# A change to a kernel

A Trainium2 kernel in Tile. Each change is traced through the code before it is run; then its result is given, and at the end why.

## The inputs

From the reference program:

~~~python
D_MODEL = 1024
BATCH = 1
SEQ = 1024
DEPTH = 2
DEC_BATCH = 8
DEC_SEQ = 16
PAST_LEN = 512
CHUNK = 64
EXPAND = 2
D_INNER = EXPAND * D_MODEL
SGU_CHUNK = 128
SGU_GROUPS = 8
SGU_GROUP_DIM = D_INNER // SGU_GROUPS
MLSTM_HEADS = 4
MLSTM_HEAD_DIM = D_INNER // MLSTM_HEADS
QKV_BLOCK = 4
QKV_NBLK = D_INNER // QKV_BLOCK
CONV_W = 4
N_MIXERS = 2
N_A = (DEPTH + 1) // 2
N_B = DEPTH // 2
RMS_EPS = 1e-6
LN_EPS = 1e-5
kernel_name = "chunk_sgu_mlstm_hybrid_step"
_drawn_inputs = setup_inputs
def setup_inputs(seed: int = 0) -> dict:
    key = jax.random.key(seed)
    ks = jax.random.split(key, 32)
    E, H, DH, D = D_INNER, MLSTM_HEADS, MLSTM_HEAD_DIM, D_MODEL
    def nrm(k, shape, scale):
        return scale * jax.random.normal(k, shape, jnp.float32)
    f_bias = jnp.broadcast_to(jnp.linspace(3.0, 6.0, H, dtype=jnp.float32), (N_B, H))
    b_gates = jnp.concatenate([nrm(ks[20], (N_B, H), 0.1), f_bias + nrm(ks[21], (N_B, H), 0.1)], axis=-1)
    return {
        'x_prompt': nrm(ks[0], (BATCH, SEQ, D), 1.0),
        'x_sample': nrm(ks[1], (DEC_BATCH, DEC_SEQ, D), 1.0),
        'state_mlstm_C': nrm(ks[2], (N_B, DEC_BATCH, H, DH, DH), 0.05),
        'state_mlstm_n': nrm(ks[3], (N_B, DEC_BATCH, H, DH), 0.1),
        'state_mlstm_m': nrm(ks[4], (N_B, DEC_BATCH, H), 1.0),
        'state_mlstm_conv': nrm(ks[5], (N_B, DEC_BATCH, CONV_W - 1, E), 1.0),
        'norm_g': 1.0 + nrm(ks[6], (DEPTH, D), 0.05),
        'final_norm_g': 1.0 + nrm(ks[7], (D,), 0.05),
        'a_w_in': nrm(ks[8], (N_A, D, 3 * E), D ** -0.5),
        'a_ln_g': 1.0 + nrm(ks[9], (N_A, E), 0.05),
        'a_ln_b': nrm(ks[10], (N_A, E), 0.02),
        'a_w_s': nrm(ks[11], (N_A, SGU_GROUPS, SGU_CHUNK, SGU_CHUNK), 0.5 * SGU_CHUNK ** -0.5),
        'a_b_s': 1.0 + nrm(ks[12], (N_A, SGU_GROUPS, SGU_CHUNK), 0.1),
        'a_w_out': nrm(ks[13], (N_A, E, D), E ** -0.5),
        'b_w_in': nrm(ks[14], (N_B, D, 2 * E), D ** -0.5),
        'b_conv_w': nrm(ks[15], (N_B, CONV_W, E), CONV_W ** -0.5),
        'b_conv_b': nrm(ks[16], (N_B, E), 0.02),
        'b_wq': nrm(ks[17], (N_B, QKV_NBLK, QKV_BLOCK, QKV_BLOCK), QKV_BLOCK ** -0.5),
        'b_wk': nrm(ks[18], (N_B, QKV_NBLK, QKV_BLOCK, QKV_BLOCK), QKV_BLOCK ** -0.5),
        'b_wv': nrm(ks[19], (N_B, QKV_NBLK, QKV_BLOCK, QKV_BLOCK), QKV_BLOCK ** -0.5),
        'b_w_gates': nrm(ks[22], (N_B, 3 * E, 2 * H), (3 * E) ** -0.5),
        'b_b_gates': b_gates,
        'b_hnorm_g': 1.0 + nrm(ks[23], (N_B, E), 0.05),
        'b_skip': 1.0 + nrm(ks[24], (N_B, E), 0.05),
        'b_w_out': nrm(ks[25], (N_B, E, D), E ** -0.5),
    }
def setup_inputs(seed=0):
    import zlib
    import numpy as np
    out = dict(_drawn_inputs(seed))
    spreads = {}
    factors = {'a_ln_b': 2.862, 'b_skip': 3.909, 'b_hnorm_g': 3.61}
    for name, (base, spread) in spreads.items():
        noise = np.random.default_rng([zlib.crc32(name.encode()), seed]).standard_normal(out[name].shape)
        drawn = base * np.exp(spread * noise) if base else spread * noise
        out[name] = __import__('jax').numpy.asarray(drawn.astype(out[name].dtype))
    for name, factor in factors.items():
        out[name] = (out[name] * factor).astype(out[name].dtype)
    return out
~~~

## The kernel

This version passes the check below. Parts that the changes do not touch are left out, as marked.

~~~python
from contextlib import ExitStack
import concourse.bass as bass
import concourse.tile as tile
from concourse import mybir
from concourse.masks import make_identity
from concourse._compat import with_exitstack
F32 = mybir.dt.float32
F32R = mybir.dt.float32r
AF = mybir.ActivationFunctionType
ALU = mybir.AluOpType
PSUM = bass.MemoryType.PSUM
DRAM = bass.MemoryType.DRAM
P = 128
D = 1024
E = 2048
NT = 9
NB = 3
BT = 384
KD = D // P
NF = E // P
H = 4
DH = 512
DC = DH // P
SB = 8
SL = 16
VA = 258
# ... lines 27 to 31 left out
def trunk_kernel(ctx: ExitStack, tc: tile.TileContext, ins: dict, outs: list):
    nc = tc.nc
    V, A, G, T, S = nc.vector, nc.scalar, nc.gpsimd, nc.tensor, nc.sync
    (y_p, y_s, sgu_v, C_p, n_p, m_p, conv_p, C_s, n_s, m_s, conv_s) = outs
    const = ctx.enter_context(tc.tile_pool(name="const", bufs=1))
    dram = ctx.enter_context(tc.tile_pool(name="dram", bufs=1, space=DRAM))
    res_stack = ctx.enter_context(ExitStack())
    res = res_stack.enter_context(tc.tile_pool(name="res", bufs=1, side="right"))
    wp = ctx.enter_context(tc.tile_pool(name="wp", bufs=6))
    rawp = ctx.enter_context(tc.tile_pool(name="rawp", bufs=4))
    small = ctx.enter_context(tc.tile_pool(name="small", bufs=4))
    def f32(ap):
        return ap.bitcast(F32)
    def split(hi, lo, src, lo_eng=None):
        A.copy(out=hi, in_=src)
        (lo_eng or V).tensor_tensor(out=lo, in0=src, in1=f32(hi), op=ALU.subtract)
    ident = const.tile([P, P], F32, name="ident")
# ... lines 49 to 57 left out
    ov = ones.rearrange("p (b j) -> p b j", b=SB)
    G.affine_select(out=bv, in_=ov, pattern=[[-SL, SB], [0, SL]], compare_op=ALU.is_ge,
                    fill=0.0, base=0, channel_multiplier=1)
    G.affine_select(out=bv, in_=bv, pattern=[[SL, SB], [0, SL]], compare_op=ALU.is_ge,
                    fill=0.0, base=SL - 1, channel_multiplier=-1)
    blk8 = const.tile([P, SB], F32, name="blk8")
    V.tensor_copy(out=blk8, in_=bv[:, :, 0])
    m_pr = const.tile([P, P], F32, name="m_pr")
    G.affine_select(out=m_pr, in_=zeros, pattern=[[1, P]], compare_op=ALU.is_ge,
                    fill=NEG, base=0, channel_multiplier=-1)
    m_sa = const.tile([P, P], F32, name="m_sa")
    msv = m_sa.rearrange("p (b j) -> p b j", b=SB)
    mpv = m_pr.rearrange("p (b j) -> p b j", b=SB)
    G.affine_select(out=msv, in_=mpv, pattern=[[-SL, SB], [0, SL]], compare_op=ALU.is_ge,
                    fill=NEG, base=0, channel_multiplier=1)
    G.affine_select(out=msv, in_=msv, pattern=[[SL, SB], [0, SL]], compare_op=ALU.is_ge,
                    fill=NEG, base=SL - 1, channel_multiplier=-1)
    rep16 = const.tile([SL, P], F32, name="rep16")
    V.tensor_copy(out=rep16.rearrange("p (b j) -> p b j", b=SB),
                  in_=ident[:SL, :SL].unsqueeze(1).to_broadcast([SL, SB, SL]))
    rep4 = const.tile([32, P], F32, name="rep4")
    V.tensor_copy(out=rep4.rearrange("p (n i) -> p n i", i=4),
                  in_=ident[:32, :32].unsqueeze(2).to_broadcast([32, 32, 4]))
    bdm = const.tile([P, 32, 4], F32, name="bdm")
    G.affine_select(out=bdm, in_=ones.rearrange("p (n o) -> p n o", o=4),
                    pattern=[[-4, 32], [0, 4]], compare_op=ALU.is_ge,
                    fill=0.0, base=0, channel_multiplier=1)
    G.affine_select(out=bdm, in_=bdm, pattern=[[4, 32], [0, 4]], compare_op=ALU.is_ge,
                    fill=0.0, base=3, channel_multiplier=-1)
    sel16 = const.tile([16, 8], F32, name="sel16")
    V.tensor_tensor(out=sel16, in0=ident[:16, 0:8], in1=ident[:16, 8:16], op=ALU.add)
    def alloc_x1(pool):
        return [pool.tile([P, D], F32, name=f"x1_{n}") for n in range(NT)]
    x1 = alloc_x1(res)
    def rows(n, pr, sa):
# ... lines 93 to 100 stand in the diff
    vb_d = [dram.tile([NT * P, DH], F32, name=f"vb_d{h}") for h in range(H)]
    sk_d = [dram.tile([DH, NT * P], F32, name=f"sk_d{h}") for h in range(H)]
    z_d = [dram.tile([DH, NT * P], F32, name=f"z_d{h}") for h in range(H)]
# ... lines 104 to 123 stand in the diff
    def rms_scale(n, junk):
        ss = small.tile([P, 1], F32, name="ss")
        A.activation(out=junk, in_=x1[n], func=AF.Square, scale=1.0 / 32.0, accum_out=ss)
        r = small.tile([P, 1], F32, name="rr")
        rsqrt_to(r, ss, RMS_EPS)
        return r
    def load_gB(vec):
        g = wp.tile([P, D], F32, name="w")
        S.dma_start(out=g, in_=vec.partition_broadcast(P))
# ... lines 133 to 139 stand in the diff
        V.scalar_tensor_tensor(out=xs, in0=x1[n], scalar=r, in1=gB, op0=ALU.mult, op1=ALU.mult)
        b, j = divmod(n, 3)
        for hf in range(2):
            tp = ps.tile([P, 4, P], F32, name="b")
            for k in range(4):
                T.transpose(tp[:, k], xs[:, (hf * 4 + k) * P:(hf * 4 + k + 1) * P], ident)
            ks = slice(hf * 4, hf * 4 + 4)
            split(xh[b][:, ks, j * P:(j + 1) * P], xl[b][:, ks, j * P:(j + 1) * P], tp)
# ... lines 148 to 153 stand in the diff
    for i, nm in enumerate(("a_ln_g", "a_ln_b")):
        S.dma_start(out=rowA[i * NF:(i + 1) * NF, 0:P], in_=ins[nm][0].rearrange("(f p) -> f p", p=P))
    S.dma_start(out=rowA[0:64, P:2 * P], in_=ins["b_conv_w"][0].rearrange("j (f p) -> (j f) p", p=P))
    for i, nm in enumerate(("b_conv_b", "b_skip", "b_hnorm_g")):
        S.dma_start(out=rowA[64 + i * NF:80 + i * NF, P:2 * P], in_=ins[nm][0].rearrange("(f p) -> f p", p=P))
    tpc = ps.tile([P, 2, P], F32, name="d", bufs=1)
    T.transpose(tpc[:, 0, :32], rowA[:32, 0:P], ident[:32, :32])
# ... lines 161 to 177 stand in the diff
            b, j = divmod(n, 3)
            js = slice(j * P, (j + 1) * P)
            pv = ps.tile([P, DH], F32, name="a", bufs=3)
            for k in range(KD):
                w = ws[k // 2]
                mm3(pv, xh[b][:, k, js], xl[b][:, k, js], w[:, 0, k % 2], w[:, 1, k % 2],
                    k == 0, k == KD - 1)
            vt = aw.tile([P, 2 * BT], F32, name="o", bufs=7)
            A.activation(out=vt[:, :DH], in_=pv, func=AF.Gelu_apprx_tanh)
            V.bn_stats(out=stats[:, n, c, :], in_=vt[:, :DH])
            A.dma_start(out=v_d[c][n * P:(n + 1) * P, :], in_=vt[:, :DH])
    rstd = aw.tile([P, NT], F32, name="rstd", bufs=1)
    for n in range(NT):
        V.bn_aggr(out=mv[:, n, :], in_=stats[:, n].rearrange("p c s -> p (c s)"))
    V.tensor_scalar(out=rstd, in0=mv[:, :, 1], scalar1=LN_EPS, scalar2=None, op0=ALU.add)
    G.tensor_tensor(out=rstd, in0=rstd, in1=mhalf.to_broadcast([P, NT]), op=ALU.pow)
    def sgu_group(g):
        wr = aw.tile([P, P], F32, name="wr", bufs=1)
        S.dma_start(out=wr, in_=ins["a_w_s"][0, g])
        G.affine_select(out=wr, in_=wr, pattern=[[-1, P]], compare_op=ALU.is_ge,
                        fill=0.0, base=0, channel_multiplier=1)
        wT = aw.tile([P, 2, P], F32, name="wT")
        tp = ps.tile([P, 2, P], F32, name="d", bufs=1)
        T.transpose(tp[:, 0], wr, ident)
        V.tensor_copy(out=wT[:, 0], in_=tp[:, 0])
        w16 = aw.tile([SL, SB, SL], F32, name="w16", bufs=1)
        V.tensor_copy(out=w16, in_=wT[:SL, 0, :SL].unsqueeze(1).to_broadcast([SL, SB, SL]))
        T.matmul(tp[:, 1], rep16, w16.rearrange("p b j -> p (b j)"), start=True, stop=True)
        V.tensor_tensor(out=wT[:, 1], in0=tp[:, 1], in1=blk, op=ALU.mult)
        rs = ps.tile([P, 2, P], F32, name="d", bufs=1)
        T.matmul(rs[:, 0], ones, wT[:, 0], start=True, stop=True)
        T.matmul(rs[:, 1], ones, wT[:, 1], start=True, stop=True)
        rsb = aw.tile([P, 2, P], F32, name="rsb")
        V.tensor_copy(out=rsb, in_=rs)
        bs = aw.tile([P, 2, P], F32, name="bs", bufs=1)
        S.dma_start(out=bs[:, 0], in_=ins["a_b_s"][0, g].partition_broadcast(P))
        V.tensor_copy(out=bs[:, 1].rearrange("p (b j) -> p b j", b=SB),
                      in_=bs[:, 0, :SL].unsqueeze(1).to_broadcast([P, SB, SL]))
        return wT, rsb, bs
    def out_proj(os_, wo, b):
        for j in range(3):
            n = 3 * b + j
            js = slice(j * P, (j + 1) * P)
            for c in range(2):
                po = ps.tile([P, DH], F32, name="c")
# ... lines 223 to 229 left out
    for g in range(8):
        os_ = []
        wT, rsb, bs = sgu_group(g)
        for i in range(2):
# ... lines 234 to 236 left out
            if i == 1:
                wo = [load_w(a_wo[2 * g + q]) for q in range(2)]
# ... lines 239 to 245 left out
            for b in range(NB):
                vh = aw.tile([P, 3, P], F32, name="vh", bufs=3)
                c, fo = divmod(f, 4)
# ... lines 249 to 297 left out
    gB = load_gB(ins["norm_g"][1])
    xh, xl = new_xT()
    for n in range(NT):
        norm_transpose(n, gB, xh, xl)
        S.dma_start(out=x1_d[n], in_=x1[n])
    res_stack.close()
    bw_stack = ExitStack()
    bw = bw_stack.enter_context(tc.tile_pool(name="bw", bufs=2, reuse_waits="tile"))
    wsm = bw.tile([P, 3, NF, 4], F32, name="wsm", bufs=1)
    for i, nm in enumerate(("b_wq", "b_wk", "b_wv")):
        S.dma_start(out=wsm[:, i], in_=ins[nm][0].rearrange("n i o -> (n i) o").rearrange("(f p) o -> p f o", p=P))
# ... lines 309 to 313 left out
        S.dma_start(out=wg[:, i], in_=ins["b_w_gates"][0][i * E:(i + 1) * E].rearrange("(f n o) e -> n f (o e)", f=NF, n=32))
    gsum = bw.tile([P, 2, NF, 8], F32, name="gsum", bufs=1)
    gtmp = bw.tile([P, NF, 8], F32, name="gtmp", bufs=1)
    for i in range(3):
        gr = ps.tile([P, NF, 4, 8], F32, name="c")
        T.matmul(gr.rearrange("p f o e -> p (f o e)"), rep4, wg[:, i].rearrange("p f x -> p (f x)"), start=True, stop=True)
        for o in range(4):
            dst = gsum[:, 1 if i == 2 else 0]
# ... lines 322 to 328 left out
    gp = [ps.tile([16, BT], F32, name="a", bufs=3) for _ in range(NB)]
    cv0 = ins["state_mlstm_conv"][0].rearrange("b j e -> (b j) e")
    for f in range(NF):
        h, fo = divmod(f, 4)
        fs = slice(fo * P, (fo + 1) * P)
# ... lines 334 to 339 left out
        G.tensor_tensor(out=bdv, in0=bdm, in1=wsm[:, 2, f].unsqueeze(1).to_broadcast([P, 32, 4]), op=ALU.mult)
# ... lines 341 to 346 left out
        S.dma_start(out=cst, in_=cv0[:, f * P:(f + 1) * P])
        tp = ps.tile([P, 3, P], F32, name="d", bufs=1)
        T.transpose(tp[:, 0, :24], cst, ident[:24, :24])
        V.tensor_copy(out=xms[:, :, 0:3], in_=tp[:, 0, :24].rearrange("p (b j) -> p b j", b=SB))
        for b in range(NB):
            pm = ps.tile([P, BT], F32, name="b")
# ... lines 353 to 366 left out
            for dst, taps in parts:
                V.tensor_scalar(out=dst, in0=taps[0], scalar1=colB[:, 0, f:f + 1], scalar2=colB[:, CONVB, f:f + 1],
                                op0=ALU.mult, op1=ALU.add)
                for t in range(1, 4):
                    V.scalar_tensor_tensor(out=dst, in0=taps[t], scalar=colB[:, t, f:f + 1], in1=dst,
                                           op0=ALU.mult, op1=ALU.add)
            A.activation(out=xc, in_=xc, func=AF.Silu)
            xc2 = bw.tile([P, 2, BT], F32R, name="xc2", bufs=3)
            split(xc2[:, 0], xc2[:, 1], xc)
            bs_ = slice(b * BT, (b + 1) * BT)
            for i, (wi, xx) in enumerate(((0, xc2), (1, xm2))):
                for q in range(2):
                    T.matmul(gp[b], gw[:, wi, f], xx[:, q], start=(f == 0 and i == 0 and q == 0),
                             stop=(f == NF - 1 and i == 1 and q == 1), skip_group_check=True)
            for i, dst in enumerate((q_d, k_d)):
                pq = ps.tile([P, BT], F32, name="c")
                mm3(pq, bd2[:, 2 * i], bd2[:, 2 * i + 1], xc2[:, 0], xc2[:, 1], True, True)
                st = bw.tile([P, BT], F32, name="st", bufs=8)
                A.copy(out=st, in_=pq)
                A.dma_start(out=dst[h][fs, bs_], in_=st)
            sk = bw.tile([P, BT], F32, name="st", bufs=8)
            A.activation(out=sk, in_=xc, func=AF.Copy, scale=colB[:, SKIP, f:f + 1])
            A.dma_start(out=sk_d[h][fs, bs_], in_=sk)
            pvv = ps.tile([P, 3, P], F32, name="d", bufs=1)
            for j in range(3):
                n = 3 * b + j
                lhs = xmp[:, 3 + n * P:3 + (n + 1) * P] if n < 8 else xsc
                T.matmul(pvv[:, j], lhs, bdv2, start=True, stop=True)
            st = bw.tile([P, 3, P], F32, name="st", bufs=8)
            A.copy(out=st, in_=pvv)
            A.dma_start(out=vb_d[h].rearrange("(n p) e -> p n e", p=P)[:, 3 * b:3 * b + 3, fs], in_=st)
        cl = bw.tile([P, 27], F32, name="cl")
        G.tensor_copy(out=cl[:, 0:3], in_=xmp[:, 1024:])
        G.tensor_copy(out=cl[:, 3:].rearrange("p (b j) -> p b j", b=SB), in_=xms[:, :, SL:])
        tp = ps.tile([P, 3, P], F32, name="d", bufs=1)
        T.transpose(tp[:27, 0], cl, ident)
        co = bw.tile([27, P], F32, name="co")
# ... lines 404 to 429 stand in the diff
    V.scalar_tensor_tensor(out=t1, in0=fg, scalar=-1.0, in1=fg, op0=ALU.mult, op1=ALU.max)
    A.activation(out=t1, in_=t1, func=AF.Exp, scale=-1.0)
    V.tensor_scalar(out=t2, in0=t1, scalar1=1.0, scalar2=None, op0=ALU.add)
    A.activation(out=t3, in_=t2, func=AF.Ln)
    lf = gt.tile([H, NTK], F32, name="rF")
    V.scalar_tensor_tensor(out=t1, in0=t2, scalar=1.0, in1=t1, op0=ALU.subtract, op1=ALU.subtract)
    V.tensor_scalar(out=t2, in0=t2, scalar1=-0.5, scalar2=1.5, op0=ALU.mult, op1=ALU.add)
    V.tensor_tensor(out=t1, in0=t1, in1=t2, op=ALU.mult)
    V.tensor_tensor(out=t3, in0=t3, in1=t1, op=ALU.subtract)
    V.scalar_tensor_tensor(out=lf, in0=fg, scalar=0.0, in1=t3, op0=ALU.min, op1=ALU.subtract)
    keep = gt.tile([H, NTK], F32, name="rC")
    G.memset(keep, 1.0)
    G.memset(keep[:, 0:1024].rearrange("p (n t) -> p n t", t=P)[:, :, 0:1], 0.0)
    G.memset(keep[:, 1024:].rearrange("p (n t) -> p n t", t=SL)[:, :, 0:1], 0.0)
    bb = gt.tile([H, NTK], F32, name="rD")
    V.tensor_tensor_scan(out=bb, data0=keep, data1=lf, initial=0.0, op0=ALU.mult, op1=ALU.add)
    mt = gt.tile([H, NTK], F32, name="rE")
    V.tensor_tensor_scan(out=mt[:, :1024], data0=lf[:, :1024], data1=ig[:, :1024], initial=0.0, op0=ALU.add, op1=ALU.max)
    for b in range(SB):
        sl = slice(1024 + b * SL, 1024 + (b + 1) * SL)
        V.tensor_tensor_scan(out=mt[:, sl], data0=lf[:, sl], data1=ig[:, sl], initial=m0T[:, b:b + 1], op0=ALU.add, op1=ALU.max)
    def ends(x):
        return (x[:, 0:1024].rearrange("p (n t) -> p n t", t=P)[:, :, P - 1],
                x[:, 1024:].rearrange("p (n t) -> p n t", t=SL)[:, :, SL - 1])
    def parts16(x, r16):
        return ((x[:, 0:1024].rearrange("p (n t) -> p n t", t=P), r16[:, 0:8].unsqueeze(2).to_broadcast([H, 8, P])),
# ... lines 456 to 462 stand in the diff
    V.tensor_copy(out=mp16[:, 8:16], in_=m0T)
# ... lines 464 to 483 stand in the diff
    for (x, r), (y, _) in zip(parts16(aa, bm16), parts16(ww, bm16)):
        V.tensor_tensor(out=y, in0=x, in1=r, op=ALU.add)
# ... lines 486 to 525 stand in the diff
        for nm, src in (("qT", q_d), ("kT", k_d), ("sk", sk_d), ("zz", z_d)):
            if nm in want:
                t = pool.tile([P, DC, P], F32, name=nm)
                S.dma_start(out=t, in_=src[h].rearrange("(c p) t -> p c t", p=P)[:, :, ts])
                got[nm] = t
        if "v" in want:
            t = pool.tile([P, DH], F32, name="vv")
            S.dma_start(out=t, in_=vb_d[h][ts, :])
            got["v"] = t
        if "cw" in want:
            t = pool.tile([P, 2, P], F32, name="cw")
# ... lines 537 to 543 stand in the diff
        return kp.rearrange("p c d -> p (c d)")
    C0 = ins["state_mlstm_C"][0]
    class Dec:
# ... lines 547 to 566 stand in the diff
        split(kv[:, 0], kv[:, 1], kw, G)
        split(kv[:, 2], kv[:, 3], g["v"], G)
# ... lines 569 to 643 stand in the diff
    wos = {}
    class Unit:
# ... lines 646 to 655 stand in the diff
        pS = ps2.tile([P, P], F32, name="sm")
        for c in range(DC):
            T.matmul(pS, g["kT"][:, c], g["qT"][:, c], start=(c == 0), stop=(c == DC - 1))
        dd = mw.tile([P, P], F32, name="dd")
        V.tensor_tensor(out=dd, in0=g["cw"][:, 0], in1=m_sa if u.smp else m_pr, op=ALU.add)
        A.activation(out=dd, in_=dd, func=AF.Exp, bias=tok[:, n, 0, h:h + 1])
        V.scalar_tensor_tensor(out=dd, in0=pS, scalar=SCALE, in1=dd, op0=ALU.mult, op1=ALU.mult)
        u.s2 = mw.tile([P, 2, P], F32R, name="s2")
        split(u.s2[:, 0], u.s2[:, 1], dd)
        va = u.va = mw.tile([P, 2, 2, VA], F32R, name="va")
        vv = g["v"].rearrange("p (a e) -> p a e", a=2)
        split(va[:, 0, :, :256], va[:, 1, :, :256], vv, G)
        V.tensor_copy(out=va[:, 0, :, 256:257], in_=ones[:, 0:2].unsqueeze(2))
# ... lines 669 to 678 stand in the diff
            u.q2 = mw.tile([P, 2, DC, P], F32R, name="q2")
            split(u.q2[:, 0], u.q2[:, 1], g["qT"], G)
    def main(u):
        h, n, va = u.h, u.n, u.va
        if n == 0:
            state["C"] = mw.tile([P, DC, 2, VA], F32, name="Cst", bufs=1)
        Cst = state["C"]
        if not u.smp:
            for c in range(DC):
                pc = ps2.tile([P, 2, DH], F32, name="acc")
                for a in range(2):
                    mm3(pc[:, a, :VA], u.k2[:, 0, c], u.k2[:, 1, c], va[:, 0, a], va[:, 1, a], True, True)
                if n == 0:
                    V.tensor_copy(out=Cst[:, c], in_=pc[:, :, :VA])
                else:
                    V.scalar_tensor_tensor(out=Cst[:, c], in0=Cst[:, c], scalar=decB[:, h, n:n + 1],
                                           in1=pc[:, :, :VA], op0=ALU.mult, op1=ALU.add)
        num = ps2.tile([P, 2, DH], F32, name="num", bufs=1)
        for a in range(2):
            o = num[:, a, :VA]
            mm3(o, u.s2[:, 0], u.s2[:, 1], va[:, 0, a], va[:, 1, a], True, not u.inter)
            if u.inter:
                Ch, Cl = state["split"]
                for c in range(DC):
# ... lines 703 to 709 stand in the diff
        else:
            A.copy(out=hn, in_=num[:, :, :VA])
        bst = small.tile([P, 2, 6], F32, name="bst")
        for a in range(2):
            V.bn_stats(out=bst[:, a], in_=hn[:, a, :256])
        bmv = small.tile([P, 2], F32, name="bmv")
        V.bn_aggr(out=bmv, in_=bst.rearrange("p a s -> p (a s)"))
        den = hn[:, 0, 256:257]
        dn = small.tile([P, 4], F32, name="dn")
        V.scalar_tensor_tensor(out=dn[:, 0:1], in0=den, scalar=-1.0, in1=den, op0=ALU.mult, op1=ALU.max)
        V.tensor_tensor(out=dn[:, 0:1], in0=dn[:, 0:1], in1=tok[:, n, 2, h:h + 1], op=ALU.max)
        V.reciprocal(out=dn[:, 1:2], in_=dn[:, 0:1])
        V.tensor_tensor(out=dn[:, 2:3], in0=dn[:, 1:2], in1=dn[:, 1:2], op=ALU.mult)
        V.tensor_scalar(out=dn[:, 2:3], in0=bmv[:, 1:2], scalar1=dn[:, 2:3], scalar2=LN_EPS, op0=ALU.mult, op1=ALU.add)
        G.tensor_tensor(out=dn[:, 2:3], in0=dn[:, 2:3], in1=mhalf, op=ALU.pow)
        V.tensor_tensor(out=dn[:, 2:3], in0=dn[:, 2:3], in1=dn[:, 1:2], op=ALU.mult)
        V.tensor_scalar(out=hn[:, :, :256], in0=hn[:, :, :256], scalar1=bmv[:, 0:1], scalar2=dn[:, 2:3],
                        op0=ALU.subtract, op1=ALU.mult)
        if n < 7:
            state["split"] = [mw.tile([P, DC, 2, VA], F32R, name=nm, bufs=1) for nm in ("Ch", "Cl")]
            for c in range(DC):
                split(state["split"][0][:, c], state["split"][1][:, c], Cst[:, c], V if c % 2 else G)
        elif n == 7:
            for c in range(DC):
                S.dma_start(out=C_p[0, 0, h, c * P:(c + 1) * P, :].rearrange("p (a e) -> p a e", a=2),
                            in_=Cst[:, c, :, :256])
            V.tensor_copy(out=ncol[:, h], in_=Cst[:, :, 0, 256])
    def gate(u):
        h, hn, g = u.h, u.hn, u.g
# ... lines 739 to 763 stand in the diff
    prep(units[0])
    for i, u in enumerate(units):
        if i:
            gate(units[i - 1])
        if i + 1 < len(units):
            prep(units[i + 1])
# ... lines 770 to 781 stand in the diff
        'b_w_in', 'b_conv_w', 'b_conv_b', 'b_wq', 'b_wk', 'b_wv', 'b_w_gates', 'b_b_gates',
        'b_hnorm_g', 'b_skip', 'b_w_out']
_OUTS = [(1, 1024, 1024), (8, 16, 1024), (1, 8, 16, 2048), (1, 1, 4, 512, 512), (1, 1, 4, 512), (1, 1, 4),
         (1, 1, 3, 2048), (1, 8, 4, 512, 512), (1, 8, 4, 512), (1, 8, 4), (1, 8, 3, 2048)]
def kernel(**inputs):
    import numpy as _np
    import concourse.bacc as _bacc
    import concourse.tile as _tile
    from concourse.bass_utils import run_bass_kernel_spmd as _run
    nc = _bacc.Bacc("TRN2", target_bir_lowering=False, num_devices=1, dynamic_dma_scratch_size=2048)
    arrays, ins, outs = {}, {}, []
    for name in _INS:
        a = _np.ascontiguousarray(inputs[name])
        arrays[f"in_{name}"] = a
        ins[name] = nc.dram_tensor(f"in_{name}", a.shape, mybir.dt.from_np(a.dtype), kind="ExternalInput").ap()
    for i, shape in enumerate(_OUTS):
        outs.append(nc.dram_tensor(f"out_{i}", shape, F32, kind="ExternalOutput").ap())
    with _tile.TileContext(nc, schedule_with_timeline_sim=True) as tc:
        trunk_kernel(tc, ins, outs)
    r = _run(nc, [arrays], core_ids=[0])
    return tuple(_np.asarray(r.results[0][f"out_{i}"]).reshape(s) for i, s in enumerate(_OUTS))
~~~

## The check

Each version is built for the chip and then run in the instruction-level simulator with its race detector on. The run must end, and the outputs must be finite and agree with the reference within bounds. A version can fail by a data race, a semaphore race, a deadlock, NaN or inf, wrong values, a read of memory that it has not written, or a refusal by the build. The simulator fills memory that was never written with NaN and refuses most reads of bytes that still belong to an earlier tile. Tile gives a tile its slot at its first write; tiles of one tag take their slots in the order in which the code first writes them, while other ready work may be reordered; a deadlock over slots is found when the kernel is built. The race detector takes semaphore waits and drains, with what follows from them, as order. Queue order serves between TensorE's matmuls and transposes, except in the row-tile case below; on another engine it does not order a compute instruction's write after an earlier compute instruction's read, whatever the distance. It also counts as data races, when nothing orders them, two engines on one PSUM bank and 32-partition quadrant, reads included; two matmuls from different row tiles of one tiling mode into one bank and quadrant; and two Pool instructions in which different Q7 cores both read or both write the same 16 partitions, the cores being counted from each operand's start partition. A wait on an engine's compute instruction covers its earlier compute instructions. Most reads of SBUF or PSUM bytes last written under another tensor's name are refused, padding included.

## Change 1, to the kernel above

~~~diff
--- before.py
+++ after.py
@@ -93,8 +93,9 @@
         if n < 8:
             return pr[0, n * P:(n + 1) * P, :]
         return sa.rearrange("b t d -> (b t) d")
-    for n in range(NT):
+    def load_x(n):
         S.dma_start(out=x1[n], in_=rows(n, ins["x_prompt"], ins["x_sample"]))
+    load_x(0)
     v_d = [dram.tile([NT * P, DH], F32, name=f"v_d{c}") for c in range(4)]
     q_d = [dram.tile([DH, NT * P], F32, name=f"q_d{h}") for h in range(H)]
     k_d = [dram.tile([DH, NT * P], F32, name=f"k_d{h}") for h in range(H)]
@@ -104,20 +105,24 @@
     cw_d = dram.tile([H, 2, NT * P], F32, name="cw_d")
     ni_d = [dram.tile([P, DH], F32, name=f"ni_d{h}") for h in range(H)]
     x1_d = [dram.tile([P, D], F32, name=f"x1_d{n}") for n in range(NT)]
-    dec_d = dram.tile([H, 16], F32, name="dec_d")
     st_d = [dram.tile([SB, 3 * SL, 2, DH], F32R, name=f"st_d{h}") for h in range(H)]
-    def load_w(view, lo_eng=None):
+    def after(ins, prev):
+        tc.add_manual_dep(ins.ins, prev.ins.name, mybir.DependencyInfo(mybir.DependencyClass.NoSync, mybir.DependencyReason.DATA),
+                          reason="holds a slot")
+    def load_w(view, lo_eng=None, prev=None):
         _, a, b = view.shape
         raw = rawp.tile([P, D], F32, name="raw")
         rv = raw.rearrange("p (a b) -> p a b", b=b)
-        S.dma_start(out=rv, in_=view)
+        ld_ = S.dma_start(out=rv, in_=view)
+        if prev is not None:
+            after(ld_, prev)
         w = wp.tile([P, 2, D], F32R, name="w")
         split(w[:, 0], w[:, 1], raw, lo_eng)
         return w.rearrange("p h (a b) -> p h a b", b=b)
     def mm3(out, lh, ll, rh, rl, first, last):
         T.matmul(out, lh, rh, start=first, stop=False)
         T.matmul(out, lh, rl, start=False, stop=False)
-        T.matmul(out, ll, rh, start=False, stop=last)
+        return T.matmul(out, ll, rh, start=False, stop=last)
     def rsqrt_to(out, in_, eps):
         V.tensor_scalar(out=out, in0=in_, scalar1=float(eps), scalar2=None, op0=ALU.add)
         G.tensor_tensor(out=out, in0=out, in1=mhalf[:out.shape[0]], op=ALU.pow)
@@ -133,7 +138,8 @@
         return g
     xT = ctx.enter_context(ExitStack())
     xtp = xT.enter_context(tc.tile_pool(name="xtp", bufs=3))
-    ps = xT.enter_context(tc.tile_pool(name="ps", bufs=2, space=PSUM))
+    ps_stack = ctx.enter_context(ExitStack())
+    ps = ps_stack.enter_context(tc.tile_pool(name="ps", bufs=2, space=PSUM))
     def norm_transpose(n, gB, xh, xl):
         xs = rawp.tile([P, D], F32, name="raw")
         r = rms_scale(n, xs)
@@ -148,6 +154,15 @@
     def new_xT():
         return ([xtp.tile([P, KD, BT], F32R, name="xh") for _ in range(NB)],
                 [xtp.tile([P, KD, BT], F32R, name="xl") for _ in range(NB)])
+    CONVB, SKIP, HNG = 4, 5, 6
+    a_w = ins["a_w_in"][0].rearrange("(k p) c -> p k c", p=P)
+    b_w = ins["b_w_in"][0].rearrange("(k p) c -> p k c", p=P)
+    gB = load_gB(ins["norm_g"][0])
+    load_x(1)
+    wfirst = [load_w(a_w[:, 2 * kk:2 * kk + 2, E:E + DH]) for kk in range(4)]
+    for n in range(2, NT):
+        load_x(n)
+    xh, xl = new_xT()
     colA = const.tile([P, 2, NF], F32, name="colA")
     colB = const.tile([P, 7, NF], F32, name="colB")
     rowA = rawp.tile([P, D], F32, name="raw")
@@ -161,17 +176,12 @@
     T.transpose(tpc[:, 1, :112], rowA[:112, P:2 * P], ident[:112, :112])
     V.tensor_copy(out=colA.rearrange("p a f -> p (a f)"), in_=tpc[:, 0, :32])
     V.tensor_copy(out=colB.rearrange("p a f -> p (a f)"), in_=tpc[:, 1, :112])
-    CONVB, SKIP, HNG = 4, 5, 6
-    a_w = ins["a_w_in"][0].rearrange("(k p) c -> p k c", p=P)
-    b_w = ins["b_w_in"][0].rearrange("(k p) c -> p k c", p=P)
-    gB = load_gB(ins["norm_g"][0])
-    xh, xl = new_xT()
     aw_stack = ExitStack()
     aw = aw_stack.enter_context(tc.tile_pool(name="aw", bufs=2))
     stats = aw.tile([P, NT, 4, 6], F32, name="stats", bufs=1)
     mv = aw.tile([P, NT, 2], F32, name="mv", bufs=1)
     for c in range(4):
-        ws = [load_w(a_w[:, 2 * kk:2 * kk + 2, E + c * DH:E + (c + 1) * DH]) for kk in range(4)]
+        ws = wfirst if c == 0 else [load_w(a_w[:, 2 * kk:2 * kk + 2, E + c * DH:E + (c + 1) * DH]) for kk in range(4)]
         for n in range(NT):
             if c == 0:
                 norm_transpose(n, gB, xh, xl)
@@ -404,26 +414,48 @@
         V.tensor_copy(out=co, in_=tp[:27, 0])
         S.dma_start(out=conv_p[0, 0, :, f * P:(f + 1) * P], in_=co[0:3])
         S.dma_start(out=conv_s[0].rearrange("b j e -> (b j) e")[:, f * P:(f + 1) * P], in_=co[3:27])
-    NTK = NT * P
     bw_stack.close()
     zs_stack = ExitStack()
     zs = zs_stack.enter_context(tc.tile_pool(name="zs", bufs=3, reuse_waits="tile"))
     gt_stack = ExitStack()
     gt = gt_stack.enter_context(tc.tile_pool(name="gt", bufs=1, reuse_waits="tile"))
+    NTK = NT * P
+    gsb = gt.tile([16, NTK], F32, name="rA")
+    for b in range(NB):
+        V.tensor_copy(out=gsb[:, b * BT:(b + 1) * BT], in_=gp[b])
+    ps_stack.close()
+    ps2 = ctx.enter_context(tc.tile_pool(name="ps2", bufs=2, space=PSUM, reuse_waits="tile"))
+    zw_ = {}
+    def z_weights(f):
+        if f < NF:
+            zw_[f] = load_w(b_w[:, :, E + f * P:E + (f + 1) * P])
+    def z_feature(f):
+        h, fo = divmod(f, 4)
+        z_weights(f + 2)
+        w = zw_.pop(f)
+        for b in range(NB):
+            pm = ps2.tile([P, BT], F32, name="sm")
+            for k in range(KD):
+                last = mm3(pm, w[:, 0, k], w[:, 1, k], xh[b][:, k], xl[b][:, k], k == 0, k == KD - 1)
+            st = zs.tile([P, BT], F32, name="st")
+            A.activation(out=st, in_=pm, func=AF.Silu)
+            A.dma_start(out=z_d[h][fo * P:(fo + 1) * P, b * BT:(b + 1) * BT], in_=st)
+        return last
+    z_weights(0)
+    z_weights(1)
+    for f in range(3):
+        z_feature(f)
     bgc = gt.tile([H, 2], F32, name="bgc")
     S.dma_start(out=bgc, in_=ins["b_b_gates"][0].rearrange("(a h) -> h a", a=2))
     m0T = gt.tile([H, SB], F32, name="m0T")
     S.dma_start(out=m0T, in_=ins["state_mlstm_m"][0].rearrange("b h -> h b"))
-    gsb = gt.tile([16, NTK], F32, name="rA")
-    for b in range(NB):
-        V.tensor_copy(out=gsb[:, b * BT:(b + 1) * BT], in_=gp[b])
     ig = gt.tile([H, NTK], F32, name="rB")
     fg = gt.tile([H, NTK], F32, name="rC")
     for b in range(NB):
+        pg = ps2.tile([P, 2, DH], F32, name="acc")
         for i, dst in enumerate((ig, fg)):
-            pg = ps.tile([P, BT], F32, name="c")
-            T.matmul(pg[:H], sel16[:, 4 * i:4 * i + 4], gsb[:, b * BT:(b + 1) * BT], start=True, stop=True)
-            V.tensor_scalar(out=dst[:, b * BT:(b + 1) * BT], in0=pg[:H], scalar1=bgc[:, i:i + 1], scalar2=None, op0=ALU.add)
+            T.matmul(pg[:H, i, :BT], sel16[:, 4 * i:4 * i + 4], gsb[:, b * BT:(b + 1) * BT], start=True, stop=True)
+            V.tensor_scalar(out=dst[:, b * BT:(b + 1) * BT], in0=pg[:H, i, :BT], scalar1=bgc[:, i:i + 1], scalar2=None, op0=ALU.add)
     t1 = gt.tile([H, NTK], F32, name="rD")
     t2 = gt.tile([H, NTK], F32, name="rE")
     t3 = gt.tile([H, NTK], F32, name="rA")
@@ -456,7 +488,7 @@
                 (x[:, 1024:].rearrange("p (n t) -> p n t", t=SL), r16[:, 8:16].unsqueeze(2).to_broadcast([H, 8, SL])))
     mp16 = gt.tile([H, 16], F32, name="mp16")
     bm16 = gt.tile([H, 16], F32, name="bm16")
-    mn16 = gt.tile([H, 16], F32, name="mn16")
+    mn16 = const.tile([H, 16], F32, name="mn16")
     me, be = ends(mt), ends(bb)
     G.memset(mp16[:, 0:1], 0.0)
     V.tensor_copy(out=mp16[:, 1:8], in_=me[0][:, 0:7])
@@ -464,20 +496,17 @@
     for q in range(2):
         V.tensor_copy(out=mn16[:, 8 * q:8 * q + 8], in_=me[q])
         V.tensor_tensor(out=bm16[:, 8 * q:8 * q + 8], in0=be[q], in1=me[q], op=ALU.subtract)
-    A.dma_start(out=m_p[0].rearrange("o h -> h o"), in_=mn16[:, 7:8])
-    A.dma_start(out=m_s[0].rearrange("b h -> h b"), in_=mn16[:, 8:16])
     de16 = gt.tile([H, 16], F32, name="de16")
     V.tensor_tensor(out=de16, in0=bm16, in1=mp16, op=ALU.add)
     A.activation(out=de16, in_=de16, func=AF.Exp)
-    A.dma_start(out=dec_d, in_=de16)
     cc_ = gt.tile([H, NTK], F32, name="rF")
     V.tensor_tensor(out=cc_, in0=bb, in1=mt, op=ALU.subtract)
-    A.dma_start(out=cw_d[:, 0], in_=cc_)
     wi_ = gt.tile([H, NTK], F32, name="rC")
     for (x, r), (y, _) in zip(parts16(cc_, mp16), parts16(wi_, mp16)):
         V.tensor_tensor(out=y, in0=x, in1=r, op=ALU.add)
     A.activation(out=wi_, in_=wi_, func=AF.Exp)
     A.dma_start(out=cw_d[:, 1], in_=wi_)
+    A.dma_start(out=cw_d[:, 0], in_=cc_)
     aa = gt.tile([H, NTK], F32, name="rA")
     V.tensor_tensor(out=aa, in0=ig, in1=bb, op=ALU.subtract)
     ww = gt.tile([H, NTK], F32, name="rB")
@@ -486,40 +515,38 @@
     A.activation(out=ww, in_=ww, func=AF.Exp)
     A.activation(out=mt, in_=mt, func=AF.Exp, scale=-1.0)
     tok = const.tile([P, NT, 3, H], F32, name="tok")
-    tpk = ps.tile([P, NT, 3, H], F32, name="d", bufs=1)
+    tpk = ps2.tile([P, 2, DH], F32, name="num", bufs=1)[:, 0, :NT * 3 * H].rearrange("p (n i h) -> p n i h", n=NT, i=3)
     for n in range(NT):
         for i, src in enumerate((aa, ww, mt)):
             T.transpose(tpk[:, n, i], src[:, n * P:(n + 1) * P], ident[:H, :H])
     V.tensor_copy(out=tok, in_=tpk)
     V.tensor_scalar(out=tok[:, :, 1], in0=tok[:, :, 1], scalar1=SCALE, scalar2=None, op0=ALU.mult)
     decB = const.tile([P, H, 16], F32, name="decB")
-    S.dma_start(out=decB.rearrange("p h c -> p (h c)"), in_=dec_d.rearrange("h c -> (h c)").partition_broadcast(P))
     dec8 = const.tile([SB, H], F32, name="dec8")
-    S.dma_start(out=dec8, in_=dec_d[:, 8:16].rearrange("h b -> b h"))
+    selh = gt.tile([H, H, P], F32, name="selh")
+    V.tensor_copy(out=selh, in_=ident[:H, :H].unsqueeze(2).to_broadcast([H, H, P]))
+    tpd = ps2.tile([P, 2, DH], F32, name="num", bufs=1)
+    for h in range(H):
+        T.matmul(tpd[:, 0, 16 * h:16 * h + 16], selh[:, h], de16, start=True, stop=True)
+    T.transpose(tpd[:SB, 1, :H], de16[:, 8:16], ident[:H, :H])
+    V.tensor_copy(out=decB.rearrange("p h c -> p (h c)"), in_=tpd[:, 0, :16 * H])
+    V.tensor_copy(out=dec8, in_=tpd[:SB, 1, :H])
     gt_stack.close()
-    zw_stack = ExitStack()
-    zw = zw_stack.enter_context(tc.tile_pool(name="zw", bufs=1, reuse_waits="tile"))
+    dw = ctx.enter_context(tc.tile_pool(name="dw", bufs=1, side="right", reuse_waits="tile"))
     dint = const.tile([P, H], F32, name="dint")
     n0t = rawp.tile([32, DH], F32, name="raw")
     S.dma_start(out=n0t, in_=ins["state_mlstm_n"][0].rearrange("b h d -> (b h) d"))
-    n0T = zw.tile([P, DC, SB, H], F32, name="n0T", bufs=1)
-    tp = ps.tile([P, DC, 32], F32, name="d", bufs=1)
+    n0T = dw.tile([P, DC, SB, H], F32, name="n0T")
+    tp = ps2.tile([P, 2, DH], F32, name="num", bufs=1)
     for c in range(DC):
-        T.transpose(tp[:, c], n0t[:, c * P:(c + 1) * P], ident[:32, :32])
-    V.tensor_copy(out=n0T.rearrange("p c b h -> p c (b h)"), in_=tp)
-    ql = [zw.tile([P, DC, 4, 2, SL], F32R, name=f"ql{i}", bufs=1) for i in range(4)]
-    for i in range(4):
-        G.memset(f32(ql[i]), 0.0)
-    selm = zw.tile([P, 2, P], F32, name="selm", bufs=1)
+        T.transpose(tp[:, 0, c * 32:(c + 1) * 32], n0t[:, c * P:(c + 1) * P], ident[:32, :32])
+    V.tensor_copy(out=n0T.rearrange("p c b h -> p (c b h)"), in_=tp[:, 0, :P])
+    selm = dw.tile([P, 2, P], F32, name="selm")
     G.memset(selm, 0.0)
-    for bb_ in range(SB):
-        for part in range(2):
-            r0 = (bb_ % 4) * 32
-            V.tensor_copy(out=selm[r0:r0 + 32, bb_ // 4, bb_ * SL:(bb_ + 1) * SL],
-                          in_=ident[r0:r0 + 32, r0 + part * SL:r0 + (part + 1) * SL]) if part == 0 else \
-                V.tensor_tensor(out=selm[r0:r0 + 32, bb_ // 4, bb_ * SL:(bb_ + 1) * SL],
-                                in0=selm[r0:r0 + 32, bb_ // 4, bb_ * SL:(bb_ + 1) * SL],
-                                in1=ident[r0:r0 + 32, r0 + SL:r0 + 2 * SL], op=ALU.add)
+    for q in range(2):
+        for r0 in range(0, P, 32):
+            o = selm[r0:r0 + 32, q, q * 64 + r0 // 2:q * 64 + r0 // 2 + SL]
+            V.tensor_tensor(out=o, in0=ident[r0:r0 + 32, r0:r0 + SL], in1=ident[r0:r0 + 32, r0 + SL:r0 + 2 * SL], op=ALU.add)
     def load_qkv(pool, h, n, want):
         got = {}
         ts = slice(n * P, (n + 1) * P)
@@ -537,7 +564,7 @@
             S.dma_start(out=t, in_=cw_d[h, :, ts].partition_broadcast(P))
             got["cw"] = t
         return got
-    def k_tokens(kT, n, h, psp, tag):
+    def k_tokens(kT, psp, tag):
         kp = psp.tile([P, DC, P], F32, name=tag)
         for c in range(DC):
             T.transpose(kp[:, c], kT[:, c], ident)
@@ -547,20 +574,22 @@
         pass
     def dec_head(h):
         d = Dec()
-        g = load_qkv(zw, h, 8, ("qT", "kT", "v", "cw"))
+        d.h = h
+        g = load_qkv(dw, h, 8, ("qT", "kT", "v", "cw"))
         qp = g["qT"]
         G.tensor_tensor(out=qp, in0=qp, in1=g["cw"][:, 1:2].to_broadcast([P, DC, P]), op=ALU.mult)
-        d.qp = qp
-        qph = zw.tile([P, DC, P], F32R, name="qph", bufs=1)
-        A.copy(out=qph, in_=qp)
-        d.qph = qph
-        pd = ps.tile([P, SB], F32, name="d", bufs=1)
+        d.q2 = dw.tile([P, DC, SB, 2, SL], F32R, name="q48")
+        qv = qp.rearrange("p c (b j) -> p c b j", b=SB)
         for c in range(DC):
-            T.matmul(pd, qp[:, c], n0T[:, c, :, h], start=(c == 0), stop=(c == DC - 1))
-        dj = zw.tile([P, SB], F32, name="dj", bufs=1)
-        V.tensor_tensor(out=dj, in0=pd, in1=blk8, op=ALU.mult)
+            A.copy(out=d.q2[:, c, :, 0], in_=qv[:, c])
+            V.tensor_tensor(out=d.q2[:, c, :, 1], in0=qv[:, c], in1=f32(d.q2[:, c, :, 0]), op=ALU.subtract)
+        pd = ps2.tile([P, 2, DH], F32, name="num", bufs=1)
+        for c in range(DC):
+            T.matmul(pd[:, 0, :SB], qp[:, c], n0T[:, c, :, h], start=(c == 0), stop=(c == DC - 1))
+        dj = dw.tile([P, SB], F32, name="dj")
+        V.tensor_tensor(out=dj, in0=pd[:, 0, :SB], in1=blk8, op=ALU.mult)
         V.tensor_reduce(out=dint[:, h:h + 1], in_=dj, axis=mybir.AxisListType.X, op=ALU.add)
-        kp = k_tokens(g["kT"], 8, h, ps, "c")
+        kp = k_tokens(g["kT"], ps2, "sm")
         kw = rawp.tile([P, DH], F32, name="raw")
         A.activation(out=kw, in_=kp, func=AF.Copy, scale=tok[:, 8, 1, h:h + 1])
         kv = wp.tile([P, 4, DH], F32R, name="w")
@@ -569,75 +598,64 @@
         for r, (kpart, vpart) in enumerate(((0, 2), (0, 3), (1, 2))):
             for q, part in enumerate((kpart, vpart)):
                 S.dma_start(out=f32(st_d[h])[:, r * SL:(r + 1) * SL, q, :], in_=f32(kv)[:, part])
-        pn = ps.tile([SB, DH], F32, name="d", bufs=1)
-        T.matmul(pn, blk8, kw, start=True, stop=True)
+        pn = ps2.tile([P, 2, DH], F32, name="num", bufs=1)
+        T.matmul(pn[:SB, 0], blk8, kw, start=True, stop=True)
         nn = rawp.tile([SB, DH], F32, name="raw")
         S.dma_start(out=nn, in_=ins["state_mlstm_n"][0, :, h])
-        V.scalar_tensor_tensor(out=nn, in0=nn, scalar=dec8[:, h:h + 1], in1=pn, op0=ALU.mult, op1=ALU.add)
-        S.dma_start(out=n_s[0, :, h, :], in_=nn)
-        d.ev = []
+        V.scalar_tensor_tensor(out=nn, in0=nn, scalar=dec8[:, h:h + 1], in1=pn[:SB, 0], op0=ALU.mult, op1=ALU.add)
+        A.dma_start(out=n_s[0, :, h, :], in_=nn)
+        d.ev = [dw.tile([P, DH], F32, name="ev", bufs=2) for _ in range(2)]
         return d
-    def dec_stream(d, h, b):
-        if b % 4 == 0:
-            d.pa = ps.tile([P, DH], F32, name="a", bufs=3)
-        bs_ = slice(b * SL, (b + 1) * SL)
-        q = ql[b % 4]
-        V.tensor_copy(out=q[:, :, b % 4, 0], in_=f32(d.qph[:, :, bs_]))
-        V.tensor_tensor(out=q[:, :, b % 4, 1], in0=d.qp[:, :, bs_], in1=f32(d.qph[:, :, bs_]), op=ALU.subtract)
-        sk = zw.tile([3 * SL, 2, DH], F32R, name="sk48", bufs=2)
+    def dec_stream(d, b):
+        h = d.h
+        sk = dw.tile([3 * SL, 2, DH], F32R, name="sk48")
         S.dma_start(out=f32(sk), in_=f32(st_d[h])[b])
+        pa = ps2.tile([32, DH], F32, name="sm")
         for hf in range(2):
-            c0 = zw.tile([P, 2, DH], F32, name="c0", bufs=5)
+            c0 = dw.tile([P, 2, DH], F32, name="c0", bufs=4)
             cv = C0[b, h, hf * 256:(hf + 1) * 256].rearrange("(c p) e -> p c e", p=P)
             S.dma_start(out=c0, in_=cv)
-            c2 = zw.tile([P, 2, 2, DH], F32R, name="c2", bufs=2)
-            A.copy(out=c2[:, 0], in_=c0)
-            (V if hf else G).tensor_tensor(out=c2[:, 1], in0=c0, in1=f32(c2[:, 0]), op=ALU.subtract)
+            c2 = wp.tile([P, 2, 2, DH], F32R, name="w")
+            split(c2[:, 0], c2[:, 1], c0, V if hf else G)
+            pc = ps2.tile([P, 2, DH], F32, name="acc")
             for cc in range(2):
                 c = hf * 2 + cc
-                lq = q[:, c].rearrange("p a b j -> p (a b j)")
-                T.matmul(d.pa, lq, c2[:, 0, cc], start=(b % 4 == 0 and c == 0), stop=False)
-                T.matmul(d.pa, lq, c2[:, 1, cc], start=False, stop=(b % 4 == 3 and c == DC - 1))
-                pc = ps.tile([P, DH], F32, name="c")
-                T.matmul(pc, sk[:, 0, c * P:(c + 1) * P], sk[:, 1, :], start=True, stop=True)
-                V.scalar_tensor_tensor(out=c0[:, cc], in0=c0[:, cc], scalar=decB[:, h, 8 + b:9 + b], in1=pc,
-                                       op0=ALU.mult, op1=ALU.add)
+                lq = d.q2[:, c, b].rearrange("p a j -> p (a j)")
+                T.matmul(pa, lq, c2[:, 0, cc], start=(c == 0), stop=False)
+                T.matmul(pa, lq, c2[:, 1, cc], start=False, stop=(c == DC - 1))
+                T.matmul(pc[:, cc], sk[:, 0, c * P:(c + 1) * P], sk[:, 1, :], start=True, stop=True)
+            V.scalar_tensor_tensor(out=c0, in0=c0, scalar=decB[:, h, 8 + b:9 + b], in1=pc, op0=ALU.mult, op1=ALU.add)
             S.dma_start(out=C_s[0, b, h, hf * 256:(hf + 1) * 256].rearrange("(c p) e -> p c e", p=P), in_=c0)
-        if b % 4 == 3:
-            ev = rawp.tile([P, DH], F32, name="raw")
-            A.copy(out=ev, in_=d.pa)
-            d.ev.append(ev)
+        A.copy(out=d.ev[b // 4][(b % 4) * 32:(b % 4) * 32 + 32], in_=pa)
         if b == SB - 1:
-            po = ps.tile([P, DH], F32, name="d", bufs=1)
+            po = ps2.tile([P, DH], F32, name="sm")
             for i in range(2):
                 T.matmul(po, selm[:, i], d.ev[i], start=(i == 0), stop=(i == 1))
             ni = rawp.tile([P, DH], F32, name="raw")
-            V.tensor_copy(out=ni, in_=po)
-            S.dma_start(out=ni_d[h], in_=ni)
-    dec_cur = None
-    for f in range(NF):
-        h, fo = divmod(f, 4)
-        fs = slice(fo * P, (fo + 1) * P)
-        w = load_w(b_w[:, :, E + f * P:E + (f + 1) * P])
-        for b in range(NB):
-            pm = ps.tile([P, BT], F32, name="b")
-            for k in range(KD):
-                mm3(pm, w[:, 0, k], w[:, 1, k], xh[b][:, k], xl[b][:, k], k == 0, k == KD - 1)
-            st = zs.tile([P, BT], F32, name="st")
-            A.activation(out=st, in_=pm, func=AF.Silu)
-            A.dma_start(out=z_d[h][fs, b * BT:(b + 1) * BT], in_=st)
-        if fo == 0:
-            dec_cur = dec_head(h)
-        for b in (2 * fo, 2 * fo + 1):
-            dec_stream(dec_cur, h, b)
-    zw_stack.close()
+            A.copy(out=ni, in_=po)
+            A.dma_start(out=ni_d[h], in_=ni)
+    def decode():
+        for h in range(H):
+            d = dec_head(h)
+            for b in range(SB):
+                dec_stream(d, b)
+                yield
+    dec_it = decode()
+    dec_done = 0
+    def dec_to(k):
+        nonlocal dec_done
+        while dec_done < k:
+            next(dec_it)
+            dec_done += 1
+    ZDEC = 16
+    for f in range(3, NF):
+        z_last = z_feature(f)
+        dec_to(min(ZDEC, -(-ZDEC * (f - 2) // (NF - 3))))
     zs_stack.close()
     xT.close()
-    gB = load_gB(ins["final_norm_g"])
     res2 = ctx.enter_context(tc.tile_pool(name="res2", bufs=1, reuse_waits="tile"))
+    mw = ctx.enter_context(tc.tile_pool(name="mw", bufs=2, reuse_waits="tile"))
     ld = ctx.enter_context(tc.tile_pool(name="ld", bufs=2, reuse_waits="tile"))
-    mw = ctx.enter_context(tc.tile_pool(name="mw", bufs=2, reuse_waits="tile"))
-    ps2 = ctx.enter_context(tc.tile_pool(name="ps2", bufs=2, space=PSUM, reuse_waits="tile"))
     b_wo = ins["b_w_out"][0].rearrange("(f p) (c e) -> f p c e", p=P, c=2)
     ncol = const.tile([P, H, DC], F32, name="ncol")
     x1 = alloc_x1(res2)
@@ -646,10 +664,12 @@
         def __init__(self, h, n):
             self.h, self.n, self.smp = h, n, n == 8
             self.inter = 0 < n < 8
+    def load_wo(h, prev):
+        wos[h] = [load_w(b_wo[4 * h + i], prev=prev) for i in range(4)]
     def prep(u):
         h, n = u.h, u.n
-        if n == 0:
-            wos[h] = [load_w(b_wo[4 * h + i]) for i in range(4)]
+        if h == 0 and n == 0:
+            load_wo(0, z_last)
         g = u.g = load_qkv(ld, h, n, ("qT", "kT", "v", "cw", "sk", "zz"))
         if h == 0:
             S.dma_start(out=x1[n], in_=x1_d[n])
@@ -669,10 +689,10 @@
         V.tensor_copy(out=va[:, 0, :, 257:258], in_=zeros[:, 0:2].unsqueeze(2))
         V.tensor_copy(out=va[:, 1, :, 256:258], in_=zeros[:, 0:4].rearrange("p (a c) -> p a c", a=2))
         if not u.smp:
-            kp = k_tokens(g["kT"], n, h, ps2, "sm")
-            kw = mw.tile([P, DH], F32, name="kw", bufs=1)
+            kp = k_tokens(g["kT"], ps2, "sm")
+            kw = rawp.tile([P, DH], F32, name="raw")
             A.activation(out=kw, in_=kp, func=AF.Copy, scale=tok[:, n, 1, h:h + 1])
-            u.k2 = mw.tile([P, 2, DC, P], F32R, name="k2")
+            u.k2 = mw.tile([P, 2, DC, P], F32R, name="k2", bufs=1)
             split(u.k2[:, 0].rearrange("p c d -> p (c d)"), u.k2[:, 1].rearrange("p c d -> p (c d)"), kw)
         if u.inter:
             G.tensor_tensor(out=g["qT"], in0=g["qT"], in1=g["cw"][:, 1:2].to_broadcast([P, DC, P]), op=ALU.mult)
@@ -703,7 +723,7 @@
                     mm3(o, u.q2[:, 0, c], u.q2[:, 1, c], Ch[:, c, a], Cl[:, c, a], False, c == DC - 1)
         hn = u.hn = mw.tile([P, 2, VA], F32, name="hn")
         if u.smp:
-            ni = mw.tile([P, DH], F32, name="ni", bufs=1)
+            ni = rawp.tile([P, DH], F32, name="raw")
             S.dma_start(out=ni, in_=ni_d[h])
             V.tensor_tensor(out=hn[:, :, :256], in0=num[:, :, :256], in1=ni.rearrange("p (a e) -> p a e", a=2), op=ALU.add)
             V.tensor_tensor(out=hn[:, 0, 256:257], in0=num[:, 0, 256:257], in1=dint[:, h:h + 1], op=ALU.add)
@@ -739,25 +759,29 @@
         pT = ps2.tile([P, DC, P], F32, name="sm")
         for c in range(DC):
             T.transpose(pT[:, c], hn[:, c // 2, (c % 2) * P:(c % 2 + 1) * P], ident)
-        og = mw.tile([P, DC, P], F32, name="og", bufs=1)
+        og = rawp.tile([P, DC, P], F32, name="raw")
         for c in range(DC):
             V.scalar_tensor_tensor(out=og[:, c], in0=pT[:, c], scalar=colB[:, HNG, 4 * h + c:4 * h + c + 1],
                                    in1=g["sk"][:, c], op0=ALU.mult, op1=ALU.add)
         V.tensor_tensor(out=og, in0=og, in1=g["zz"], op=ALU.mult)
-        u.o2 = mw.tile([P, 2, DC, P], F32R, name="o2")
+        u.o2 = mw.tile([P, 2, DC, P], F32R, name="o2", bufs=1)
         split(u.o2[:, 0], u.o2[:, 1], og, G)
     def project(u):
         h, n, o2, wo = u.h, u.n, u.o2, wos[u.h]
         py = ps2.tile([P, 2, DH], F32, name="acc")
         for e in range(2):
             for c in range(DC):
-                mm3(py[:, e], o2[:, 0, c], o2[:, 1, c], wo[c][:, 0, e], wo[c][:, 1, e], c == 0, c == DC - 1)
+                last = mm3(py[:, e], o2[:, 0, c], o2[:, 1, c], wo[c][:, 0, e], wo[c][:, 1, e], c == 0, c == DC - 1)
+        if n == 7 and h + 1 < H:
+            load_wo(h + 1, last)
         xv = x1[n].rearrange("p (c e) -> p c e", c=2)
         V.tensor_tensor(out=xv, in0=xv, in1=py, op=ALU.add)
         if h == H - 1:
-            ys = mw.tile([P, D], F32, name="ys", bufs=1)
+            if n == 0:
+                state["g"] = load_gB(ins["final_norm_g"])
+            ys = rawp.tile([P, D], F32, name="raw")
             r = rms_scale(n, ys)
-            V.scalar_tensor_tensor(out=ys, in0=x1[n], scalar=r, in1=gB, op0=ALU.mult, op1=ALU.mult)
+            V.scalar_tensor_tensor(out=ys, in0=x1[n], scalar=r, in1=state["g"], op0=ALU.mult, op1=ALU.mult)
             A.dma_start(out=rows(n, y_p, y_s), in_=ys)
     state = {}
     units = [Unit(h, n) for h in range(H) for n in range(NT)]
@@ -770,12 +794,15 @@
         main(u)
         if i:
             project(units[i - 1])
+        dec_to(min(4 * SB, ZDEC + SB * (i // NT) + min(i % NT + 1, SB)))
     gate(units[-1])
     project(units[-1])
     pn = ps2.tile([P, P], F32, name="sm")
     T.transpose(pn[:16], ncol.rearrange("p h c -> p (h c)"), ident)
     no = mw.tile([16, P], F32, name="no", bufs=1)
     V.tensor_copy(out=no, in_=pn[:16])
+    S.dma_start(out=m_p[0].rearrange("o h -> h o"), in_=mn16[:, 7:8])
+    S.dma_start(out=m_s[0].rearrange("b h -> h b"), in_=mn16[:, 8:16])
     S.dma_start(out=n_p[0, 0].rearrange("h (c p) -> (h c) p", p=P), in_=no)
 _INS = ['x_prompt', 'x_sample', 'state_mlstm_C', 'state_mlstm_n', 'state_mlstm_m', 'state_mlstm_conv',
         'norm_g', 'final_norm_g', 'a_w_in', 'a_ln_g', 'a_ln_b', 'a_w_s', 'a_b_s', 'a_w_out',
~~~

### Trace

1. The diff in order.
   - `load_x`: the x1 loads are split up and interleaved with the `gB` and `wfirst` loads.
   - `dec_d` is removed. `after` and `prev` add NoSync edges, and `mm3` returns its last matmul.
   - `ps` moves to its own `ps_stack`. `gB`, `wfirst` and `new_xT` move earlier.
   - `gsb` is copied out of `gp` early, `ps` is closed and `ps2` opened (tags sm, acc, num). `z_feature` is new, and the gates use `acc`.
   - `mn16` moves to const, with its DMAs at the end. `decB` and `dec8` are now made by TensorE, `decB` through `selh`.
   - `dw` opens on the right side (n0T, selm, q48, sk48, c0, ev, loads). c2 takes tag `w`.
   - Decode becomes a generator, partly run inside the unit loop.
   - `load_wo` moves to `project` at n == 7. kw, ni, og and ys move to tag `raw`. k2 and o2 get bufs=1. Final `gB` is loaded late.

2. First phase. Tag `w` has 6 slots: `gB` takes one and `wfirst` four. The c=1 weights take the sixth, then slots freed as `gB` (read last at n=8) and the c=0 weights finish. `raw` takes four loads, then `rowA`, then `xs`, each loaded raw being released by its split. x1[1] through x1[8] are loaded before `norm_transpose` reads them. Closed.

3. PSUM. `ps2` has num at 2 banks × 1, acc at 2 × 2 and sm at 1 × 2, which is 8. It opens after `ps_stack.close()`, so no sum beyond 8 arises. The `gp` sums are read into `gsb` before that. `pg[:H, i, :BT]` is 384 columns inside one bank per i. `tpk` has 108 columns. Each fits one bank.

4. Is `decB` right? `selh[k, h, p] = ident[k, h]`, so the matmul with K=4 gives `de16[h, :]` on all 128 partitions at columns 16h to 16h+15. Each has start=True on disjoint columns; the Trainium skill's PSUM page says this clears bits, not data, and nothing accumulates later. The transpose of `de16[:, 8:16]` gives [8, 4] in bank 1, which is `dec8`'s [b, h]. `selh` and `de16` are in `gt`, and Tile tracks their readers across the close. Values agree with the removed DRAM trip.

5. `n0T`: four [32,128] transposes land at columns 32c with (b h) inside, and the copy takes 128 columns as (c b h). Correct.

6. Decode values. `q2[:, c, b]` is [128, 2, 16], so `pa` has 32 rows: 0 to 15 for the hi part, 16 to 31 for lo. b=0 goes to ev[0][0:32], b=3 to ev[0][96:128], b=7 to ev[1][96:128]; all rows are written before `po`. `selm` for q=1, r0=96 is at columns 64+48=112 to 127, which is b=7; ident's columns r0..r0+15 and r0+16..r0+31 sum both halves. q=0, r0=0 gives columns 0 to 15. The two ident inputs start in one quadrant. The remaining selm cells are zero by memset. `pc` is fully written by two matmuls before the VectorE read, each in its own bank; the in-place c0 update follows the split's reads by tile tracking.

7. Who writes `ni_d` and `dint` before use? `dec_to` reaches 16 in the z loop: f=3 gives ceil(16/12)=2, f=15 is capped at 16, so heads 0 and 1 are done. At i=7 the count is 24 (head 2), read at i=26. At i=16 it is 32 (head 3), read at i=35. All precede their reads.

8. Does `load_wo(h+1)` at n == 7 deadlock, since `wos[h]` is still needed by `project` of n=8? Trip i=8: gate(7), prep(9), main(8), project(7) with four new `w`, and `dec_to` stays at 24, so no c2 follows. Old four plus two new make 6; new #3 and #4 wait for project(8). Their raws hold 2 of 4 slots. Trip i=9: gate(8) takes `og`, prep(10) takes `kw`, using the other two; main(9) and project(8) take no raw at h<3. project(8) therefore runs, `w` is released, and decode's kv comes later in tag order. i=17 is the same with `dec_to` at 32, and i=26 has no decode left. No cycle.

9. k2 with bufs=1: prep(i+1) comes before main(i) in code, so k2(i+1) waits for main(i)'s matmuls. The matmuls of main(i) take acc and num, neither held by prep(i+1). The pending `kw` holds one raw slot. At i=9 the count is R3, R4, og, kw(10), which is 4; main(9) needs no raw, so kw(10) frees. For main(8), `ni` sits behind kw(9), whose k2 waits only on main(7). o2(8) waits on project(7), which is earlier. Other ready work may be reordered, so no hang.

10. Final `gB` at i=28: wo(3) four plus one is 5 slots, decode over. In z phase, weights f, f+1, f+2 hold 3, leaving 3 for kv and c2. During head 0 in the unit loop, wo holds 4 and c2 rotates through 2. Of the PSUM tags, each c2 step needs only acc and sm in code order.

11. The NoSync edges run from the later DMA to a matmul already traced, so they add no backward edge. They only order scheduling; data hazards keep their own edges.

12. Space, last phase, in bytes: const about 6176 (nine 512-byte tiles plus small ones, the left-out lines inferred from use), small 768, wp 49152, rawp 16384. dw: 512+1024+2048·3+1024+4096+32+4096+16384+4096 = 37408. res2 36864, ld 22528. mw: 1024+2048+8256+4096+8192+8256+16512+4160+4096+512 = 57152. Sum 226432. With 224 KiB active less the 2048 scratch, about 227,200; about 700 bytes remain. It fits, narrowly. The z phase with xtp at 73728 and zs 4608 stays near 188000.

13. Side order: `dw` is on the right after `res` closed, with `reuse_waits="tile"`; `xT` closes on the left after `zs` and `gt`. The c0, q48 and x1 bytes are separated by those waits. Every new tile is fully written in the parts read. GpSimd touches no PSUM in new lines: its split of c2 reads c0 and c2 in SBUF.

14. Weighing: no race, value fault or slot cycle was found. The riskiest new access is `load_wo(h+1)` while `wos[h]` is live, closed by `dec_to`'s `min(i % NT + 1, SB)`, which issues no decode tile at i=8. The thin space total is the remaining uncertainty. A pass is expected.

Verdict before the run: it passes the check (chance of passing: 82 in 100).

### Result

The version passed the check.

## Why change 1 passed

A near version deadlocked:

~~~text
DeadlockException: Deadlock detected!
Tile cw_16752 (needed by I-16753, InstDMACopy from kernel.py::564) is waiting for a slot of tag 'cw' (without tag= or offset=, a tile's tag is its name) of pool 'ld' (bufs=2); all of that tag's slots are held by cw_16429, cw_16579.
Tile qT_16742 (needed by I-16743, InstDMACopy from kernel.py::556) is waiting for a slot of tag 'qT' (without tag= or offset=, a tile's tag is its name) of pool 'ld' (bufs=2); all of that tag's slots are held by qT_16419, qT_16569.
[cut]
~~~

From that version to this one:

~~~diff
--- before.py
+++ after.py
@@ -795,5 +795,5 @@
         if i:
             project(units[i - 1])
-        dec_to(min(4 * SB, ZDEC + SB * (i // 10) + min(i % 10 + 1, SB)))
+        dec_to(min(4 * SB, ZDEC + SB * (i // NT) + min(i % NT + 1, SB)))
     gate(units[-1])
     project(units[-1])
~~~

The risk is a decode step issued between `load_wo(h + 1, last)` and the `project` that frees the old weights. In the near version the count is 24 + 7 = 31 at i=16 and 32 at i=17. `project(units[16])` has n == 7, so four new `w` tiles are asked for while four are live; two get slots and two wait for `project(units[17])`. The last `dec_stream` follows, and its `c2`, also tag `w`, queues behind them. Its `pa` (tag `sm`) cannot be written first, so `pT` in `gate(units[17])`, later in that tag, waits too. `project(units[17])` needs that gate: a cycle. In tag `acc` the step's two `pc` tiles stand ahead of `py`: their matmuls read only `sk`, but the in-place `c0` update that frees them must wait for the split into `c2`, so `py` gets no slot either. Later `prep` calls stall at `pS`, also `sm`, and keep `cw` and `qT`; the message's holders are likely units 19 and 20, with unit 21 waiting.

With `SB * (i // NT) + min(i % NT + 1, SB)` the count is 24 at i=7 and i=8, and 32 at i=16 and i=17, so the trips that call `load_wo` issue no decode. At i=9 and i=18 `project` of n=8 is printed first. The rule is the checker's stated order of first writes within a tag; the message confirms the deadlock.

On a chip. No chip run of this version is shown, and a pass in the simulator leaves that open.

The trace in hindsight. The forecast was right. Step 8 decided it: `dec_to` adds nothing at i=8 or i=17 while `wos[h]` is live. It followed the `w` and `raw` slots but not the PSUM tags `sm` and `acc`, through which a stray decode step closes the cycle; step 10 only touched on them.

Step 7 is false in "ceil(16/12)=2": `NF - 3` is 13, so it is ceil(16/13), also 2. "f=15 is capped at 16" is false too: the expression is exactly 16 before `min`.

Step 12's 226432 sums correctly, but its 6176 for const rests on left-out lines. The result settles that the kernel fits, not the exact number of bytes left. It also settles the slot doubts of steps 8 to 10 for this build.

To carry over. When side work that shares a rotating tag is interleaved with a loop that prefetches into that tag before the old tiles are released, count per trip whether any side step falls between prefetch and release. Then follow the other tags that the stalled side step must write first, PSUM tags included.
